# Residual tiles in the MLP staging pools, first up-projection weights prepared ahead, spill stores issued from GpSimd

A Trainium2 kernel in Tile, reviewed for correctness before it was run.

## The reference

~~~python
import math
import jax, jax.numpy as jnp
from jax import lax
import numpy as np
D_MODEL = 1024
BATCH = 1
SEQ = 1024
DEPTH = 1
D_MIX = D_MODEL
POOL_WINDOWS = (2, 4, 8, 16)
POOL_GROUPS = len(POOL_WINDOWS)
POOL_CH = 64
POOL_WIDTH = POOL_GROUPS * POOL_CH
MAX_WIN = max(POOL_WINDOWS)
HGRN_WIDTH = D_MIX - POOL_WIDTH
HGRN_HEAD_DIM = 128
HGRN_HEADS = HGRN_WIDTH // HGRN_HEAD_DIM
CHUNK = 64
D_FF = 4 * D_MODEL
RMS_EPS = 1e-5
IN_WIDTH = POOL_WIDTH + 4 * HGRN_WIDTH
kernel_name = "hymba_pool_hgrn2_hybrid"
def rms_norm(x, g, eps=RMS_EPS):
    xf = x.astype(jnp.float32)
    y = xf * lax.rsqrt(jnp.mean(xf * xf, axis=-1, keepdims=True) + eps)
    return (y * g.astype(jnp.float32)).astype(x.dtype)
def pool_mixer(u, w, scale):
    B, S, _ = u.shape
    uf = u.astype(jnp.float32)
    c = jnp.cumsum(uf, axis=1)
    cp = jnp.pad(c, ((0, 0), (MAX_WIN, 0), (0, 0)))
    t = jnp.arange(S)
    groups = []
    for gi, win in enumerate(POOL_WINDOWS):
        lo, hi = gi * POOL_CH, (gi + 1) * POOL_CH
        win_sum = c[:, :, lo:hi] - cp[:, MAX_WIN - win:MAX_WIN - win + S, lo:hi]
        cnt = jnp.minimum(t + 1, win).astype(jnp.float32)[None, :, None]
        groups.append(win_sum / cnt - uf[:, :, lo:hi])
    p = jnp.stack(groups, axis=2)
    y = jnp.einsum('bsgc,gcd->bsgd', p, w.astype(jnp.float32)).reshape(B, S, POOL_WIDTH)
    return (y * scale.astype(jnp.float32)).astype(u.dtype)
def _to_chunks(t, B, S):
    return t.reshape(B, S // CHUNK, CHUNK, HGRN_HEADS, HGRN_HEAD_DIM).transpose(1, 0, 3, 2, 4)
def hgrn2_mixer(q_raw, f_raw, i_raw, g_raw, lb, norm_g):
    B, S, _ = q_raw.shape
    z = f_raw.astype(jnp.float32)
    lbf = lb.astype(jnp.float32)
    log_f = jnp.logaddexp(jnp.log(lbf), jnp.log1p(-lbf) + jax.nn.log_sigmoid(z))
    k = (1.0 - lbf) * jax.nn.sigmoid(-z)
    q = jax.nn.silu(q_raw.astype(jnp.float32))
    v = i_raw.astype(jnp.float32)
    qc, kc, vc, fc = (_to_chunks(a, B, S) for a in (q, k, v, log_f))
    causal = jnp.tril(jnp.ones((CHUNK, CHUNK), dtype=bool))[None, None, :, :, None]
    def chunk_step(state, inp):
        qb, kb, vb, lfb = inp
        b = jnp.cumsum(lfb, axis=2)
        diff = jnp.where(causal, b[:, :, :, None, :] - b[:, :, None, :, :], -jnp.inf)
        scores = jnp.einsum('bhtk,bhsk,bhtsk->bhts', qb, kb, jnp.exp(diff))
        o = (jnp.einsum('bhts,bhsv->bhtv', scores, vb)
             + jnp.einsum('bhtk,bhkv->bhtv', qb * jnp.exp(b), state))
        b_last = b[:, :, -1:, :]
        new_state = (jnp.exp(b_last[:, :, 0, :])[..., None] * state
                     + jnp.einsum('bhsk,bhsv->bhkv', kb * jnp.exp(b_last - b), vb))
        return new_state, o
    s0 = jnp.zeros((B, HGRN_HEADS, HGRN_HEAD_DIM, HGRN_HEAD_DIM), jnp.float32)
    _, o = lax.scan(chunk_step, s0, (qc, kc, vc, fc))
    o = o.transpose(1, 0, 3, 2, 4).reshape(B, S, HGRN_HEADS, HGRN_HEAD_DIM)
    o = o * lax.rsqrt(jnp.mean(o * o, axis=-1, keepdims=True) + RMS_EPS)
    o = o.reshape(B, S, HGRN_WIDTH) * norm_g.astype(jnp.float32)
    o = o * jax.nn.silu(g_raw.astype(jnp.float32))
    return o.astype(q_raw.dtype)
def setup_inputs(seed: int = 0) -> dict:
    key = jax.random.key(seed)
    ks = jax.random.split(key, 12)
    f32 = jnp.float32
    x = jax.random.normal(ks[0], (BATCH, SEQ, D_MODEL), f32)
    norm_mix_g = 1.0 + 0.05 * jax.random.normal(ks[1], (DEPTH, D_MODEL), f32)
    w_in = jax.random.normal(ks[2], (DEPTH, D_MODEL, IN_WIDTH), f32) * D_MODEL ** -0.5
    pool_w = jax.random.normal(ks[3], (DEPTH, POOL_GROUPS, POOL_CH, POOL_CH), f32) * POOL_CH ** -0.5
    pool_scale = 1.0 + 0.1 * jax.random.normal(ks[4], (DEPTH, POOL_WIDTH), f32)
    hgrn_lb_logits = 0.5 * jax.random.normal(ks[5], (DEPTH, HGRN_WIDTH), f32)
    hgrn_norm_g = 1.0 + 0.05 * jax.random.normal(ks[6], (DEPTH, HGRN_WIDTH), f32)
    w_out = jax.random.normal(ks[7], (DEPTH, D_MIX, D_MODEL), f32) * D_MIX ** -0.5
    norm_mlp_g = 1.0 + 0.05 * jax.random.normal(ks[8], (DEPTH, D_MODEL), f32)
    w_up = jax.random.normal(ks[9], (DEPTH, D_MODEL, D_FF), f32) * D_MODEL ** -0.5
    w_down = jax.random.normal(ks[10], (DEPTH, D_FF, D_MODEL), f32) * D_FF ** -0.5
    final_norm_g = 1.0 + 0.05 * jax.random.normal(ks[11], (D_MODEL,), f32)
    return {"x": x, "norm_mix_g": norm_mix_g, "w_in": w_in, "pool_w": pool_w,
            "pool_scale": pool_scale, "hgrn_lb_logits": hgrn_lb_logits,
            "hgrn_norm_g": hgrn_norm_g, "w_out": w_out, "norm_mlp_g": norm_mlp_g,
            "w_up": w_up, "w_down": w_down, "final_norm_g": final_norm_g}
def reference(x, norm_mix_g, w_in, pool_w, pool_scale, hgrn_lb_logits, hgrn_norm_g,
              w_out, norm_mlp_g, w_up, w_down, final_norm_g):
    lb_cum = jnp.cumsum(jax.nn.softmax(hgrn_lb_logits.astype(jnp.float32), axis=0), axis=0)
    lower_bounds = lb_cum - lb_cum[0:1]
    splits = [POOL_WIDTH + j * HGRN_WIDTH for j in range(4)]
    for l in range(DEPTH):
        h = rms_norm(x, norm_mix_g[l])
        u = h @ w_in[l]
        u_pool, q_raw, f_raw, i_raw, g_raw = jnp.split(u, splits, axis=-1)
        y_pool = pool_mixer(u_pool, pool_w[l], pool_scale[l])
        y_hgrn = hgrn2_mixer(q_raw, f_raw, i_raw, g_raw, lower_bounds[l], hgrn_norm_g[l])
        x = x + jnp.concatenate([y_pool, y_hgrn], axis=-1) @ w_out[l]
        h2 = rms_norm(x, norm_mlp_g[l])
        x = x + jnp.square(jax.nn.relu(h2 @ w_up[l])) @ w_down[l]
    return rms_norm(x, final_norm_g)
_drawn_inputs = setup_inputs
def setup_inputs(seed=0):
    import zlib
    import numpy as np
    out = dict(_drawn_inputs(seed))
    spreads = {}
    factors = {}
    for name, (base, spread) in spreads.items():
        noise = np.random.default_rng([zlib.crc32(name.encode()), seed]).standard_normal(out[name].shape)
        drawn = base * np.exp(spread * noise) if base else spread * noise
        out[name] = __import__('jax').numpy.asarray(drawn.astype(out[name].dtype))
    for name, factor in factors.items():
        out[name] = (out[name] * factor).astype(out[name].dtype)
    return out
~~~

## The kernel before

This version passed the check below.

Parts that the change does not touch are left out, as marked.

~~~python
from contextlib import ExitStack
import numpy as np
import concourse.bass as bass
import concourse.tile as tile
from concourse import mybir
from concourse.masks import make_identity
from concourse._compat import with_exitstack
F32 = mybir.dt.float32
F32R = mybir.dt.float32r
BF16 = mybir.dt.bfloat16
U8 = mybir.dt.uint8
AF = mybir.ActivationFunctionType
ALU = mybir.AluOpType
P = 128
S = 1024
D = 1024
NT = S // P
KT = D // P
POOL_W = 256
HW = 768
NH = 6
D_FF = 4096
EPS = 1e-5
WINDOWS = (2, 4, 8, 16)
PAD = 16
FILL = 160
MIXED_AT = 3
LAGS = {"start": 9, "near": (3, 0), "level": 4, "64": 3, "keys": 3, "updates": 1, "output": 6}
WARM_UP = 14
MIX_ORDER = (2, 3, 4, 5, 6, 0, 1, 7)
LEVELS = (1, 2, 4, 8, 16, 32)
FIRST_ORDER = (1, 2, 5, 6, 3, 7, 4)
ORDER = (1, 5, 6, 3, 7, 2, 4)
DOWN_ORDER = (1, 5, 3, 6, 7, 2, 4)
UP_GROUPS = D_FF // (4 * P)
DOWN_GROUPS = UP_GROUPS // 2
# ... lines 37 to 64 left out
):
    nc = tc.nc
    pe, act, dve, pool = nc.tensor, nc.scalar, nc.vector, nc.gpsimd
    const = ctx.enter_context(tc.tile_pool(name="const", bufs=1))
    small = ctx.enter_context(tc.tile_pool(name="small", bufs=4))
    filler = ctx.enter_context(tc.tile_pool(name="filler", bufs=1))
    filler.tile([P, FILL], U8, name="filler")
    big = ctx.enter_context(tc.tile_pool(name="big", bufs=4))
    psd = tc.alloc_tile_pool(name="psd", bufs=3, space=bass.MemoryType.PSUM)
    pss = tc.alloc_tile_pool(name="pss", bufs=2, space=bass.MemoryType.PSUM)
    psm = tc.alloc_tile_pool(name="psm", bufs=3, space=bass.MemoryType.PSUM)
    def dense_ps(name):
        return psd.tile([P, 512], F32, tag="dense", name=name)
    def score_ps(name):
        return pss.tile([P, 512], F32, tag="score", name=name)
    def misc_ps(name):
        return psm.tile([P, 512], F32, tag="misc", name=name)
    ident = const.tile([P, P], F32, name="ident")
    make_identity(nc, ident)
    nhalf = const.tile([P, NT], F32, name="nhalf")
    pool.memset(nhalf, -0.5)
    junk = const.tile([P, 512], BF16, name="junk")
    def bcast_row(row, name):
        t = const.tile([P, D], F32, tag="gb", name=name)
        nc.sync.dma_start(t, row.partition_broadcast(P))
        return t
    def split(hi, lo, src):
        act.copy(hi, src)
        dve.tensor_tensor(out=lo, in0=src, in1=hi.bitcast(F32), op=ALU.subtract)
# ... lines 94 to 98 left out
    def rstd_of(ss, n, width, small, name):
        ms = small.tile([P, n], F32, tag="ms", name=f"ms_{name}")
        dve.tensor_scalar(ms, ss, 1.0 / width, EPS, op0=ALU.mult, op1=ALU.add)
        r = small.tile([P, n], F32, tag="rstd", name=f"rstd_{name}")
        pool.tensor_tensor(out=r, in0=ms, in1=nhalf[:, :n], op=ALU.pow)
        return r
    def transposed(src, hi, lo, col, name):
        for b in range(2):
            pt = misc_ps(f"pt_{name}_{b}")
# ... lines 108 to 111 left out
    def big_pair(name):
        return [
            tuple(big.tile([P, KT, 512], F32R, tag="big", name=f"{name}_{part}{h}") for part in ("hi", "lo"))
# ... lines 115 to 117 left out
    wring["split"] += [ctx.enter_context(tc.tile_pool(name="wsplit", bufs=4))]
    wraw = tc.alloc_tile_pool(name="wraw", bufs=2)
    wring["raw"] += [wraw]
    def load_w(src, shape, name, queue=nc.sync):
        n = wring["n"]
        wring["n"] += 1
        raw = wring["raw"][n % len(wring["raw"])].tile([P, *shape], F32, tag="raw", name=f"raw_{name}")
        queue.dma_start(raw, src)
        pool_ = wring["split"][n % len(wring["split"])]
        hi = pool_.tile([P, *shape], F32R, tag="whi", name=f"whi_{name}")
        lo = pool_.tile([P, *shape], F32R, tag="wlo", name=f"wlo_{name}")
# ... lines 129 to 132 left out
    mixp = tc.alloc_tile_pool(name="mixp", bufs=NH, side="right")
    mix = [None] * KT
    with ExitStack() as pa:
        cmix = pa.enter_context(tc.tile_pool(name="cmix", bufs=1))
        dmask = cmix.tile([P, 32], U8, name="dmask")
        lmask = cmix.tile([P, len(LEVELS) * 2, NT // 2, 32], U8, name="lmask")
        ones = cmix.tile([P, 32], F32, name="ones")
        pconst = cmix.tile([P, 2, PAD + 1], F32, name="pconst")
        g1 = cmix.tile([P, KT], F32, name="g1")
        pscale = cmix.tile([P, 2], F32, name="pscale")
        hg = cmix.tile([P, NH], F32, name="hg")
        lbl = cmix.tile([P, NH], F32, name="lbl")
        lb = cmix.tile([P, NH], F32, name="lb")
        om = cmix.tile([P, NH], F32, name="om")
        pw = cmix.tile([P, 2, P], F32, name="pw")
        ha = pa.enter_context(tc.tile_pool(name="ha", bufs=2))
        HALF = S // 2
# ... lines 150 to 164 left out
        warm = small.tile([P, 1], F32, tag="ss", name="warm")
# ... lines 166 to 171 left out
        def load_xt(h, b, tag, bufs=2):
            t = ha.tile([P, 2, HALF], F32, tag=tag, name=f"xt_{h}_{b}", bufs=bufs)
            nc.sync.dma_start(t, x_t_v[:, 2 * b:2 * b + 2, h * HALF:(h + 1) * HALF])
            return t
        def load_rows(i):
            t = ha.tile([P, D], F32, tag=("T", "Kn")[i % 2], name=f"xn_{i}", bufs=1)
            nc.sync.dma_start(t, x[0, i * P:(i + 1) * P, :])
            return t
        scores = ha.tile([P, NT, P], F32, name="scores", tag="scores", bufs=1)
# ... lines 181 to 184 left out
        rms_col = const.tile([P, NT], F32, name="rms_col")
        rms_row = const.tile([P, S], F32, tag="gb", name="rms_row")
        def split_xt(t, h, b):
            for e in range(2):
                j = 2 * b + e
                hi, lo = hT[h][0][:, j, :], hT[h][1][:, j, :]
                act.activation(hi, t[:, e, :], AF.Copy, scale=g1[:, j:j + 1])
                dve.scalar_tensor_tensor(
                    out=lo, in0=t[:, e, :], scalar=g1[:, j:j + 1], in1=hi.bitcast(F32), op0=ALU.mult, op1=ALU.subtract
                )
        def row_scales(h, tiles):
            ss = small.tile([P, 4], F32, tag="sso", name=f"ssx_{h}")
            for i, t in enumerate(tiles):
                squares = ha.tile([P, D], BF16, tag="pair", name=f"squares_{h}_{i}", bufs=3)
                act.activation(squares, t, AF.Square, accum_out=ss[:, i:i + 1])
            ms = small.tile([P, 4], F32, tag="ms", name=f"msx_{h}")
            dve.tensor_scalar(ms, ss, 1.0 / D, EPS, op0=ALU.mult, op1=ALU.add)
            r = rms_col[:, 4 * h:4 * h + 4]
            pool.tensor_tensor(out=r, in0=ms, in1=nhalf[:, :4], op=ALU.pow)
            rb = ha.tile([P, 4, P], F32, tag="pair", name=f"rb_{h}", bufs=3)
# ... lines 205 to 209 left out
        def finish(work):
            while True:
                try:
                    next(work)
                except StopIteration as end:
                    return end.value
        def dense_V(pair, ws, i):
            if i == 0:
                for hd in (2 * pair, 2 * pair + 1):
                    vts[hd] = ha.tile([P, NT, P], F32, tag="V", name=f"V_{hd}", bufs=3)
# ... lines 220 to 233 left out
        def scaled_V(pair, ps, i):
            for hd in range(2):
                for e in range(2):
# ... lines 237 to 239 left out
                    )
        def col_tile(c0, name):
            return load_w(w_in_v[:, :, c0:c0 + P], [KT, P], name)
        def dense_T(dst, w, h, name):
            ps = dense_ps(f"ps_{name}_{h}")
# ... lines 245 to 257 left out
        def forget(f, k, w, h, hd):
# ... lines 259 to 262 left out
            dve.tensor_scalar(k, k, om[:, hd:hd + 1], None, op0=ALU.mult)
            pool.tensor_scalar(f, f, om[:, hd:hd + 1], lb[:, hd:hd + 1], op0=ALU.mult, op1=ALU.add)
        def head_tiles(hd):
            return [ha.tile([P, S], F32, tag=tag, name=f"{tag}_{hd}") for tag in "QFK"]
        def gate_input(hd):
            return ha.tile([P, S], F32, tag="G", name=f"g_{hd}", bufs=1)
# ... lines 269 to 272 left out
        xts, xns, w0 = {}, [], []
        for b, tag in enumerate("QQKK"):
            xts[0, b] = load_xt(0, b, tag)
            split_xt(xts[0, b], 0, b)
            if b < 2:
                c0 = V0
                w0.append(load_w(w_in_v[:, 4 * b:4 * b + 4, c0:c0 + 256], [4, 256], f"v0_{b}"))
        xns = [load_rows(i) for i in range(4)]
        wq = q_weights(0)
        wf = f_weights(0)
        for b, tag in enumerate("FFGS"):
            xts[1, b] = load_xt(1, b, tag, 2 if tag == "F" else 1)
            split_xt(xts[1, b], 1, b)
        xns += [load_rows(i) for i in range(4, NT)]
        pool.memset(ones, 1.0)
        mraw = ha.tile([P, len(LEVELS) * 2 + 1, 32], mybir.dt.int32, tag="Kn", name="mraw", bufs=1)
        nc.sync.dma_start(mraw, masks_in)
        nc.sync.dma_start(pconst, pool_const)
        nc.sync.dma_start(pscale, pool_scale)
        nc.sync.dma_start(hg, hgrn_norm_g)
        nc.sync.dma_start(lbl, hgrn_lb_logits)
        for k in range(2):
            for e in range(2):
                nc.sync.dma_start(pw[e * 64:(e + 1) * 64, k, e * 64:(e + 1) * 64], pool_w[0, 2 * k + e])
        for li in range(0, 2 * len(LEVELS), 2):
            act.copy(lmask[:, li:li + 2], mraw[:, li:li + 2, None, :].to_broadcast([P, 2, NT // 2, 32]))
        act.copy(dmask, mraw[:, 2 * len(LEVELS), :])
        mx = small.tile([P, NH], F32, tag="lbt", name="lb_shift")
        dve.tensor_tensor(out=mx, in0=lbl, in1=lbl, op=ALU.subtract)
        ex = small.tile([P, NH], F32, tag="lbt", name="lb_exp")
        act.activation(ex, mx, AF.Exp)
        rc = small.tile([P, NH], F32, tag="lbt", name="lb_rcp")
        dve.reciprocal(rc, ex)
        sm = small.tile([P, NH], F32, tag="lbt", name="lb_soft")
        dve.tensor_tensor(out=sm, in0=ex, in1=rc, op=ALU.mult)
        dve.tensor_tensor(out=lb, in0=sm, in1=sm, op=ALU.subtract)
        dve.tensor_scalar(om, lb, -1.0, 1.0, op0=ALU.mult, op1=ALU.add)
        q, f, k = head_tiles(0)
        for h in range(2):
# ... lines 312 to 315 left out
            row_scales(h, xns[4 * h:4 * h + 4])
            for e, ps in enumerate(vps):
                scaled_V(0, ps, 4 * h + 2 * e)
            finish(first_q)
            finish(forget(f, k, wf, h, 0))
        def column_sums(ps, terms, cols):
            for g in range(4):
                pe.matmul(ps[g * 32:(g + 1) * 32, cols], ones, terms[:, :, g, :], start=True, stop=True)
        def hgrn(hd, q, f, k, vt):
            sc = scores
            d0 = ha.tile([P, S], F32, tag="pair", name=f"d0_{hd}", bufs=3)
            dve.tensor_tensor(out=d0, in0=q, in1=k, op=ALU.mult)
            dve.tensor_tensor(out=q, in0=q, in1=f, op=ALU.mult)
            d1 = ha.tile([P, HALF], F32, tag="pair", name=f"d1_{hd}", bufs=3)
# ... lines 330 to 332 left out
            dec = ha.tile([P, S], F32, tag="T", name=f"dec_{hd}", bufs=1)
# ... lines 334 to 350 left out
            for li, m in enumerate(LEVELS[1:], 1):
                if m > 2:
                    t_m, off = deepen(q, k, t_m, dec, off, m // 2)
                kq = ha.tile([P, 2, HALF], F32, tag="pair", name=f"kq_{hd}_{m}", bufs=3)
# ... lines 355 to 359 left out
                for c in range(NT // 2):
                    for g in range(2):
                        pe.matmul(
                            strided(ps[g * 64:(g + 1) * 64], c * 32, [(128, 2), (1, 32)]),
                            ks[:, c * P + g * 64:c * P + (g + 1) * 64], qs[:, :, c, g * 32:(g + 1) * 32],
                            start=True, stop=True,
                        )
                for g in range(2):
# ... lines 368 to 377 left out
            for i in (0, 4, 1, 5, 2, 6, 3, 7):
                a = i // 4 * 64
                pe.matmul(
                    ps[a:a + 64, i * 64:(i + 1) * 64], k[:, i * P + a:i * P + a + 64],
                    q[:, i * P + 64 - a:i * P + P - a], start=True, stop=True,
                )
            act.copy(sc[:64, :4, 64:], ps[:64, :256].rearrange("p (c t) -> p c t", c=4))
            act.copy(sc[64:, 4:, :64], ps[64:, 256:].rearrange("p (c t) -> p c t", c=4))
            t_m, off = deepen(q, k, t_m, dec, off, 64)
            kn = ha.tile([P, NT, P], F32, tag="Kn", name=f"kn_{hd}", bufs=1)
            st = ha.tile([P, NT, P], F32, tag="S", name=f"st_{hd}", bufs=1)
# ... lines 389 to 397 left out
            for b in range(2):
                pu = misc_ps(f"pu_{hd}_{b}")
                for c in range(4 - b):
                    i = 4 * b + c
                    pe.matmul(pu[:, c * P:(c + 1) * P], kn[:, i, :], vt[:, i, :], start=True, stop=True)
                pus.append(pu)
            for c in range(NT - 1):
                i, nxt = storage_tile(c), storage_tile(c + 1)
                u = pus[i // 4][:, (i % 4) * P:(i % 4 + 1) * P]
                if c == 0:
                    dve.tensor_copy(st[:, nxt, :], u)
                else:
                    dve.scalar_tensor_tensor(
                        out=st[:, nxt, :], in0=st[:, i, :], scalar=t_m[:, i:i + 1], in1=u, op0=ALU.mult, op1=ALU.add,
                    )
            yield LAGS["output"]
            on = ha.tile([P, NT, P], F32, tag="Kn", name=f"on_{hd}", bufs=1)
            for b in range(2):
                po = misc_ps(f"po_{hd}_{b}")
                for c in range(4):
                    i = 4 * b + c
                    pe.matmul(po[:, c * P:(c + 1) * P], sc[:, i, :], vt[:, i, :], start=True, stop=i == 0)
                    if i:
                        pe.matmul(po[:, c * P:(c + 1) * P], q[:, i * P:(i + 1) * P], st[:, i, :], start=False, stop=True)
                ss = small.tile([P, 4], F32, tag="sso", name=f"sso_{hd}_{b}")
                for c in range(4):
# ... lines 424 to 430 left out
        def deepen(q, k, t_m, dec, off, m):
            n = S // (2 * m)
            dve.tensor_tensor(out=queries(q, m), in0=queries(q, m), in1=sibling(t_m, False, m), op=ALU.mult)
            dve.tensor_tensor(out=keys(k, m), in0=keys(k, m), in1=sibling(t_m, True, m), op=ALU.mult)
            tv = t_m.rearrange("p (n two) -> p n two", two=2)
            nxt = dec[:, off:off + n]
            dve.tensor_tensor(out=nxt, in0=tv[:, :, 0], in1=tv[:, :, 1], op=ALU.mult)
            return nxt, off + n
        def mixed(hd, on, gate):
            t = mixp.tile([P, S], F32, tag="mix", name=f"mix_{2 + hd}")
# ... lines 441 to 449 left out
        def by_chunk(ap, h):
            v = ap.rearrange("p (c two t) -> p c two t", two=2, t=P)[:, :, h, :]
            return v[:, :, ::-1] if h else v
        def pool_input(kt):
            u = ha.tile([P, S], F32, tag="GQ"[kt], name=f"u_{kt}", bufs=1 + kt)
# ... lines 455 to 457 left out
            wins = [ha.tile([P, S], F32, tag=tag, name=f"win{tag}_{kt}") for tag in "KF"]
            prev = u
            for lev in range(2 * kt + 2):
                sh = 1 << lev
                w = wins[lev % 2]
                dve.tensor_copy(w[:, :sh], prev[:, :sh])
                dve.tensor_tensor(out=w[:, sh:], in0=prev[:, sh:], in1=prev[:, :S - sh], op=ALU.add)
                prev = w
            for e in range(2):
# ... lines 467 to 474 left out
        def pool_output(kt, u):
            t = ha.tile([P, S], F32, tag="V", name=f"mix_{kt}", bufs=3)
            for b in range(2):
                ps = misc_ps(f"psp_{kt}_{b}")
                pe.matmul(ps, pw[:, kt, :], u[:, b * 512:(b + 1) * 512], start=True, stop=True)
                for h in range(2):
                    c0 = h * 512 + b * 256
                    dve.tensor_scalar(
                        t[:, c0:c0 + 256].rearrange("p (c t) -> p c t", t=P), by_chunk(ps, h),
                        pscale[:, kt:kt + 1], None, op0=ALU.mult,
                    )
            mix[kt] = t
        def beside(hd):
            if hd + 1 < NH:
# ... lines 489 to 495 left out
                if hd % 2 == 1:
                    pair = (hd + 1) // 2
                    vw = v_weights(pair)
                    for i in range(0, NT, 2):
                        ps = yield from dense_V(pair, vw, i)
                        scaled_V(pair, ps, i)
            else:
                u0 = yield from pool_input(0)
                u1 = yield from pool_input(1)
# ... lines 505 to 511 left out
        with tc.manual_schedule(engines={mybir.EngineType.PE}):
# ... lines 513 to 531 left out
            mixed(NH - 1, on, gates[NH - 1])
        def row_block(src, r0, n, c0, name):
            return load_w(src[r0 * P:(r0 + n) * P, c0:c0 + 512].rearrange("(j p) c -> p j c", p=P), [n, 512], name)
        ws = [None] * (KT // 2)
        for j in MIX_ORDER[:-1:2]:
            ws[j // 2] = row_block(w_out[0], j // 2 * 2, 2, 0, f"wo_0_{j // 2}")
        mT = big_pair("mT")
        for h in range(2):
            for j in MIX_ORDER:
                split(mT[h][0][:, j, :], mT[h][1][:, j, :], mix[j][:, h * 512:(h + 1) * 512])
    mixp.release()
    for pool_ in (psm, pss, psd):
        pool_.release()
    psb = ctx.enter_context(tc.tile_pool(name="psb", bufs=8, space=bass.MemoryType.PSUM, reuse_waits="tile"))
    big2 = ctx.enter_context(tc.tile_pool(name="big2", bufs=3, side="right", reuse_waits="tile"))
    def bank(name):
        return psb.tile([P, 512], F32, tag="bank", name=name)
    def pair_of(pool_, name):
        t = pool_.tile([P, 2, 4, 512], F32R, tag="big", name=name)
        return t[:, 0], t[:, 1]
    def spill(shape, name):
        return dram.tile(shape, F32, name=name, tag=name)
    dram = ctx.enter_context(tc.tile_pool(name="dram", bufs=1, space=bass.MemoryType.DRAM))
    def sub(out_, a, b):
        dve.tensor_tensor(out=out_, in0=a, in1=b, op=ALU.subtract)
    def add(out_, a, b):
        dve.tensor_tensor(out=out_, in0=a, in1=b, op=ALU.add)
    ctx.enter_context(tc.manual_schedule(engines={mybir.EngineType.PE}))
    x_mid = [spill([P, D], f"x_mid{i}") for i in range(NT)]
    with ExitStack() as pb:
        xb = pb.enter_context(tc.tile_pool(name="xb", bufs=NT, reuse_waits="tile"))
        quadp = pb.enter_context(tc.tile_pool(name="quadp", bufs=4, reuse_waits="tile"))
        g2 = bcast_row(norm_mlp_g, "g2")
        xs = {}
        for i in range(NT):
            xs[i, 0] = xb.tile([P, 512], F32, tag="x", name=f"xl_{i}")
        wo1 = [pair_of(big2, f"wo_1_{b}") for b in range(2)]
        for b in range(2):
            raw = quadp.tile([P, 4, 512], F32, tag="quad", name=f"raw_wo_1_{b}")
            nc.sync.dma_start(raw, w_out[0][4 * b * P:(4 * b + 4) * P, 512:].rearrange("(j p) c -> p j c", p=P))
            for i in range(4 * b, 4 * b + 4):
                nc.sync.dma_start(xs[i, 0], x[0, i * P:(i + 1) * P, :512])
            for e in range(2):
                ks = slice(2 * e, 2 * e + 2)
                split(wo1[b][0][:, ks], wo1[b][1][:, ks], raw[:, ks])
        def out_weight(dh, j):
            hi, lo = wo1[j // 4] if dh else ws[j // 2]
            e = j % 4 if dh else j % 2
            return hi[:, e, :], lo[:, e, :]
        def rstd_of_parts(parts, name):
            for n, ss in enumerate(parts):
                t = small.tile([P, 1], F32, tag="part", name=f"ms{n}_{name}", bufs=8)
                if n == 0:
                    dve.tensor_scalar(t, ss, 1.0 / D, EPS, op0=ALU.mult, op1=ALU.add)
                else:
                    dve.scalar_tensor_tensor(out=t, in0=ss, scalar=1.0 / D, in1=ms, op0=ALU.mult, op1=ALU.add)
                ms = t
            r = small.tile([P, 1], F32, tag="rstd", name=f"rstd_{name}")
            pool.tensor_tensor(out=r, in0=ms, in1=nhalf[:, :1], op=ALU.pow)
            return r
        quad = {k: quadp.tile([P, 4, 512], F32, tag="quad", name=f"quad_{k[0]}{k[1]}") for k in ((0, 1), (1, 0), (0, 0), (1, 1))}
        sss = [small.tile([P, 2], F32, tag="ss2", name=f"ss2_{i}", bufs=8) for i in range(NT)]
        def rows_out(i, dh, ps):
            xh, cs = xs[i, dh], slice(dh * 512, (dh + 1) * 512)
            add(xh, ps, xh)
            act.activation(junk, xh, AF.Square, accum_out=sss[i][:, dh:dh + 1])
            nc.sync.dma_start(x_mid[i][:, cs], xh)
        def rows_normed(i):
            r = rstd_of_parts([sss[i][:, e:e + 1] for e in range(2)], f"n2_{i}")
            for dh in range(2):
                cs = slice(dh * 512, (dh + 1) * 512)
                dve.scalar_tensor_tensor(out=hns[i][:, cs], in0=xs[i, dh], scalar=r, in1=g2[:, cs], op0=ALU.mult, op1=ALU.mult)
        def mlp_input(i):
            for dh in range(2):
                pt = bank(f"pt_h2_{i}_{dh}")
                for j in range(4):
# ... lines 608 to 610 left out
        h2 = {}
        def operand(n, pool_, src):
            h2[n] = pair_of(pool_, f"h2op_{n}")
            split(*h2[n], src)
        def mixed_blocks(i):
            b11, b12, b21, b22 = (quad[k][:, :, i % 4 * P:(i % 4 + 1) * P] for k in ((0, 0), (0, 1), (1, 0), (1, 1)))
            sub(b11, b12, b11)
            split(*(t[:, :, i % 4 * P:(i % 4 + 1) * P] for t in h2[5]), b11)
            sub(b11, b22, b11)
            sub(b12, b22, b12)
            sub(b21, b21, b11)
        def product_out(step, dh):
            pso = {i: bank(f"ps_o_{dh}_{i}") for i in step}
            for n, j in enumerate(MIX_ORDER):
                for i in step:
                    m, c = mT[i // 4], i % 4 * P
# ... lines 627 to 631 left out
        his = [wring["split"][0].tile([P, D], F32, tag="whi", name=f"hn_{n}") for n in range(2)]
        los = [wring["split"][0].tile([P, 2, 512], F32, tag="wlo", name=f"xr_{n}") for n in range(2)]
        hns = {i: his[i % 2] for i in range(NT)}
        for i in range(NT):
            xs[i, 1] = los[i % 4 // 2][:, i % 2]
        for i in range(NT):
            nc.sync.dma_start(xs[i, 1], x[0, i * P:(i + 1) * P, 512:])
            product_out([i], 1)
            rows_normed(i)
            if i:
                mlp_input(i - 1)
            if i == 4:
                operand(1, big, quad[0, 0])
                operand(2, big, quad[1, 0])
                h2[5] = pair_of(big2, "h2op_5")
            if i > 4:
                mixed_blocks(i - 1)
        hid_out = [{n: spill([P, 4, 512], f"hid{n}_{g}") for n in range(1, 8)} for g in range(DOWN_GROUPS)]
        def up_weights(g, rawps):
            w = {}
            for (dk, fh), rawp in zip(((0, 0), (1, 0), (0, 1), (1, 1)), rawps):
                t = rawp.tile([P, 4, 256], F32, tag="raw", name=f"raw_wu_{g}_{fh}{dk}")
                c0 = (2 * g + fh) * 256
                nc.sync.dma_start(t, w_up_v[:, 4 * dk:4 * dk + 4, c0:c0 + 256])
                w[fh, dk] = t
            return w
        def up_product(g, n, src, ps, fresh):
            pool_ = wring["split"][0]
            hi = pool_.tile([P, 4, 256], F32R, tag="whi", name=f"whi_wu_{g}_{n}")
            lo = pool_.tile([P, 4, 256], F32R, tag="wlo", name=f"wlo_wu_{g}_{n}")
            split(hi, lo, src)
            for e in range(2):
                fc = slice(e * P, (e + 1) * P)
                for k in range(4):
                    mm3(
                        ps[e], (hi[:, k, fc], lo[:, k, fc]), (h2[n][0][:, k, :], h2[n][1][:, k, :]),
                        fresh and k == 0, k == 3, not fresh,
                    )
                yield e
        def up_banks(g, key):
            return [bank(f"ps_u{key}_{g}_{e}") for e in range(2)]
        w_first = up_weights(0, [wraw, wraw])
        first = {"a": up_banks(0, "a"), "b": up_banks(0, "b")}
        for n, key, dk in ((1, "a", 0), (2, "b", 1)):
            for _ in up_product(0, n, w_first[0, dk], first[key], True):
                pass
            if n == 1:
                mlp_input(7)
                mixed_blocks(7)
        operand(6, big, quad[0, 0])
        operand(3, big, quad[1, 1])
        operand(7, big2, quad[0, 1])
        operand(4, big2, quad[1, 0])
    with ExitStack() as pc:
        rawp = pc.enter_context(tc.tile_pool(name="rawp", bufs=2, reuse_waits="tile"))
        sums = pc.enter_context(tc.tile_pool(name="sums", bufs=2, reuse_waits="tile"))
        hq = pc.enter_context(tc.tile_pool(name="hq", bufs=8, reuse_waits="tile"))
        def up_group(g, order):
            if g:
                w = up_weights(g, [wraw, wraw, rawp, rawp])
                banks = {}
            else:
                w = dict(w_first)
                for fh, dk in ((1, 0), (1, 1)):
                    w[fh, dk] = t = rawp.tile([P, 4, 256], F32, tag="raw", name=f"raw_wu_{g}_{fh}{dk}")
                    nc.sync.dma_start(t, w_up_v[:, 4 * dk:4 * dk + 4, fh * 256:(fh + 1) * 256])
                banks = dict(first)
            s, c = {}, {}
            store, at = hid_out[g // 2], slice(g % 2 * 2, g % 2 * 2 + 2)
            def weights(n):
                if n == 5:
                    s[0] = sums.tile([P, 4, 256], F32, tag="sum", name=f"wsum_{g}")
                    add(s[0], w[1, 0], w[1, 1])
                elif n == 6:
                    sub(s[0], s[0], w[0, 0])
                elif n == 3:
                    sub(s[0], w[0, 1], s[0])
                elif n == 7:
                    s[1] = sums.tile([P, 4, 256], F32, tag="sum", name=f"wdif_{g}")
                    sub(s[1], w[0, 0], w[1, 0])
                return {1: w[0, 0], 2: w[0, 1], 3: s.get(0), 4: w[1, 1], 5: s.get(0), 6: s.get(0), 7: s.get(1)}[n]
            def quarter(name):
                return hq.tile([P, 2, 512], F32, tag="hq", name=f"{name}_{g}")
            def relu2(t):
                dve.scalar_tensor_tensor(out=t, in0=t, scalar=0.0, in1=t, op0=ALU.max, op1=ALU.mult)
            def keep(n, t):
                nc.sync.dma_start(store[n][:, at, :], t)
            def sums_out(n, e, ps):
                q = {1: 11, 2: 11, 5: 22, 7: 22, 6: 12, 3: 12, 4: 21}[n]
                if e == 0 and n in (1, 5, 6, 4):
                    c[q] = quarter(f"h{q}")
                if n in (1, 5, 6):
                    act.copy(c[q][:, e, :], ps)
                elif n == 4:
                    act.activation(c[q][:, e, :], ps, AF.Relu)
                    dve.tensor_tensor(out=c[q][:, e, :], in0=ps, in1=c[q][:, e, :], op=ALU.mult)
                else:
                    add(c[q][:, e, :], ps, c[q][:, e, :])
                    if e:
                        relu2(c[q])
            for n in order:
                key = {1: "a", 6: "a", 7: "a", 4: "a", 5: "c", 3: "c", 2: "b"}[n]
                if g == 0 and n in (1, 2):
                    for e in range(2):
                        sums_out(n, e, banks[key][e])
                else:
                    fresh = key not in banks
                    if fresh:
                        banks[key] = up_banks(g, key)
                    for e in up_product(g, n, weights(n), banks[key], fresh):
                        sums_out(n, e, banks[key][e])
                if n in (2, 7, 4):
                    keep({2: 1, 7: 4, 4: 2}[n], c[{2: 11, 7: 22, 4: 21}[n]])
                if n == order[-2]:
                    s3 = quarter("hs3")
                    sub(s3, c[11], c[12])
                    keep(7, s3)
                    add(c[12], c[12], c[22])
                    keep(5, c[12])
                    s2 = quarter("hs2")
                    sub(s2, c[12], c[11])
                    keep(6, s2)
            s4 = quarter("hs4")
            sub(s4, c[21], s2)
            keep(3, s4)
        for g in range(UP_GROUPS):
            up_group(g, ORDER if g else FIRST_ORDER)
    wraw.release()
    w_down_v = w_down[0].rearrange("(g h e p) d -> p g h e d", p=P, h=2, e=2)
    with ExitStack() as pd:
        hraw = pd.enter_context(tc.tile_pool(name="hraw", bufs=3, reuse_waits="tile"))
        big3 = pd.enter_context(tc.tile_pool(name="big3", bufs=2, reuse_waits="tile"))
        gf = bcast_row(final_norm_g[None, :], "gf")
        places = [big, big, big, big2, big2, big, big2]
        xs, sss = [None] * NT, [[] for _ in range(NT)]
        def squares(i, cs, name):
            ss = small.tile([P, 1], F32, tag="ss3", name=f"ss3_{i}_{name}", bufs=16)
            act.activation(junk[:, :cs.stop - cs.start], xs[i][:, cs], AF.Square, accum_out=ss)
            sss[i].append(ss)
        def final_scale(i, dh, y):
            cs = slice(dh * 512, (dh + 1) * 512)
            dve.tensor_tensor(out=y[:, cs], in0=xs[i][:, cs], in1=gf[:, cs], op=ALU.mult)
        def final_rows(i, y):
            r = rstd_of_parts(sss[i], f"n3_{i}")
            for h in range(2):
                cs = slice(h * 512, (h + 1) * 512)
                if h:
                    act.mul(y[:, cs], y[:, cs], r)
                else:
                    dve.scalar_tensor_tensor(out=y[:, cs], in0=xs[i][:, cs], scalar=r, in1=gf[:, cs], op0=ALU.mult, op1=ALU.mult)
                (nc.sync, act)[h].dma_start(out[0, i * P:(i + 1) * P, cs], y[:, cs])
        def load_group(g):
            w, held = [], []
            for h in range(2):
                pool_ = big3 if g else places.pop(0)
                held.append(pool_)
                t = pool_.tile([P, 4, D], F32, tag="big", name=f"raw_wd_{g}_{h}")
                for e in range(2):
                    nc.sync.dma_start(t[:, 2 * e:2 * e + 2, :], w_down_v[:, 2 * g + e, h])
                w.append(t)
            return w, held
        def weights(w, n):
            w11, w12, w21, w22 = (t[:, :, s * 512:(s + 1) * 512] for t in w for s in range(2))
            if n == 5:
                sub(w11, w12, w11)
            elif n == 6:
                sub(w12, w22, w12)
                sub(w22, w22, w11)
            elif n == 4:
                sub(w21, w21, w22)
            return {1: w11, 2: w21, 3: w22, 4: w21, 5: w11, 6: w22, 7: w12}[n]
        def operands(g, n):
            if n == DOWN_ORDER[0]:
                groups[g] = load_group(g)
                if g == 0:
                    for i in range(NT):
                        xs[i] = wring["split"][0].tile([P, D], F32, tag=("whi", "wlo")[i % 2], name=f"x_{i}")
                        nc.sync.dma_start(xs[i], x_mid[i])
            raw = hraw.tile([P, 4, 512], F32, tag="hraw", name=f"hraw_{g}_{n}")
            nc.sync.dma_start(raw, hid_out[g][n])
            pools = [places.pop(0) for _ in range(2)]
            a = pair_of(pools[0], f"hop_{g}_{n}")
            split(*a, raw)
            b = pair_of(pools[1], f"wdop_{g}_{n}")
            split(*b, weights(groups[g][0], n))
            return pools, a, b
        groups, banks, ys, scales, finals = {}, {}, {}, [], []
        products = [(g, n) for g in range(DOWN_GROUPS) for n in DOWN_ORDER]
        ahead = operands(*products[0])
        for at, (g, n) in enumerate(products):
            last = g == DOWN_GROUPS - 1
            pools, a, b = ahead
            if at + 1 < len(products):
                ahead = operands(*products[at + 1])
            if last and n == DOWN_ORDER[-2]:
                for i in scales:
                    final_scale(i, 1, ys[i])
            key = "y" if n in (5, 3) else "z" if n == 2 else "x"
            fresh = (g, key) not in banks
            if fresh:
                banks[g, key] = [bank(f"ps_d{key}_{g}_{e}") for e in range(4)]
            for e in range(4):
                ps, tc_ = banks[g, key][e], slice(e * P, (e + 1) * P)
                for k in range(4):
                    mm3(ps, (a[0][:, k, tc_], a[1][:, k, tc_]), (b[0][:, k, :], b[1][:, k, :]), fresh and k == 0, k == 3, not fresh)
                for i, dh in {1: [(e, 0)], 5: [(e + 4, 1)], 3: [(e, 1)], 6: [(e, 1)], 7: [(e + 4, 1)], 2: [(e, 0)], 4: [(e + 4, 0)]}[n]:
                    cs = slice(dh * 512, (dh + 1) * 512)
                    add(xs[i][:, cs], ps, xs[i][:, cs])
                    if last and n in (6, 7, 2, 4):
                        squares(i, cs, dh)
                        ys[i] = groups[g][0][i // 4][:, i % 4, :]
                        if n in (6, 7):
                            scales.append(i)
                        else:
                            finals.append(i)
                            if len(finals) > 1:
# ... lines 848 to 852 left out
_INS = [
# ... lines 854 to 856 left out
_BY_COLUMN = ["norm_mix_g", "pool_scale", "hgrn_lb_logits", "hgrn_norm_g"]
_OUTS = [((1, S, D), "float32")]
def _constants():
    s, col = np.arange(P)[:, None], np.arange(32)[None, :]
    masks = np.zeros((P, 2 * len(LEVELS) + 1, 32), np.int32)
    for li, m in enumerate(LEVELS):
        for odd in range(2):
            masks[:, 2 * li + odd, :] = s // m == 2 * ((s // 64 * 32 + col) // m) + odd
    masks[:, -1, :] = s % 32 == col
    pc = np.zeros((P, 2, PAD + 1), np.float32)
    for kt in range(2):
        for e in range(2):
            win = WINDOWS[2 * kt + e]
            pc[e * 64:(e + 1) * 64, kt, :PAD] = win / np.minimum(np.arange(PAD) + 1, win)
            pc[e * 64:(e + 1) * 64, kt, PAD] = 1.0 / win
    return {"masks": masks, "pool_const": pc}
def kernel(**inputs):
    import concourse.bacc as _bacc
# ... lines 875 to 886 left out
    for name, a in {**given, **_constants()}.items():
        arrays[f"in_{name}_dram"] = a
        args.append(nc.dram_tensor(f"in_{name}_dram", a.shape, _mybir.dt.from_np(a.dtype), kind="ExternalInput").ap())
    for i, (shape, dtype) in enumerate(_OUTS):
        dt = _mybir.dt.from_np(np.dtype(dtype))
        args.append(nc.dram_tensor(f"out_{i}_dram", shape, dt, kind="ExternalOutput").ap())
# ... lines 893 to 897 left out
~~~

## The change

The pools `rawp` and `sums` are opened before the output projection. Their slots first hold the left half of the residual rows and later the up-projection weights, so the separate `xb` pool goes away. The first group's remaining weights can then load early, and the weight splits for products 1, 2, 5 and 6 are made ahead of the matmuls that use them. Stores of `x_mid` and of the hidden sums move to the GpSimd queue so that they do not sit among the loads on sync.

~~~diff
--- before.py
+++ after.py
@@ -557,15 +557,17 @@
     def add(out_, a, b):
         dve.tensor_tensor(out=out_, in0=a, in1=b, op=ALU.add)
     ctx.enter_context(tc.manual_schedule(engines={mybir.EngineType.PE}))
     x_mid = [spill([P, D], f"x_mid{i}") for i in range(NT)]
+    rawp = tc.alloc_tile_pool(name="rawp", bufs=2, reuse_waits="tile")
+    sums = tc.alloc_tile_pool(name="sums", bufs=2, reuse_waits="tile")
     with ExitStack() as pb:
-        xb = pb.enter_context(tc.tile_pool(name="xb", bufs=NT, reuse_waits="tile"))
         quadp = pb.enter_context(tc.tile_pool(name="quadp", bufs=4, reuse_waits="tile"))
         g2 = bcast_row(norm_mlp_g, "g2")
         xs = {}
-        for i in range(NT):
-            xs[i, 0] = xb.tile([P, 512], F32, tag="x", name=f"xl_{i}")
+        for n, (pool_, tag) in enumerate(((rawp, "raw"), (rawp, "raw"), (sums, "sum"), (sums, "sum"))):
+            t = pool_.tile([P, 2, 512], F32, tag=tag, name=f"xl_{n}")
+            xs[2 * n, 0], xs[2 * n + 1, 0] = t[:, 0], t[:, 1]
         wo1 = [pair_of(big2, f"wo_1_{b}") for b in range(2)]
         for b in range(2):
             raw = quadp.tile([P, 4, 512], F32, tag="quad", name=f"raw_wo_1_{b}")
             nc.sync.dma_start(raw, w_out[0][4 * b * P:(4 * b + 4) * P, 512:].rearrange("(j p) c -> p j c", p=P))
@@ -594,9 +596,9 @@
         def rows_out(i, dh, ps):
             xh, cs = xs[i, dh], slice(dh * 512, (dh + 1) * 512)
             add(xh, ps, xh)
             act.activation(junk, xh, AF.Square, accum_out=sss[i][:, dh:dh + 1])
-            nc.sync.dma_start(x_mid[i][:, cs], xh)
+            nc.gpsimd.dma_start(x_mid[i][:, cs], xh)
         def rows_normed(i):
             r = rstd_of_parts([sss[i][:, e:e + 1] for e in range(2)], f"n2_{i}")
             for dh in range(2):
                 cs = slice(dh * 512, (dh + 1) * 512)
@@ -646,21 +648,32 @@
                 h2[5] = pair_of(big2, "h2op_5")
             if i > 4:
                 mixed_blocks(i - 1)
         hid_out = [{n: spill([P, 4, 512], f"hid{n}_{g}") for n in range(1, 8)} for g in range(DOWN_GROUPS)]
-        def up_weights(g, rawps):
-            w = {}
-            for (dk, fh), rawp in zip(((0, 0), (1, 0), (0, 1), (1, 1)), rawps):
-                t = rawp.tile([P, 4, 256], F32, tag="raw", name=f"raw_wu_{g}_{fh}{dk}")
-                c0 = (2 * g + fh) * 256
-                nc.sync.dma_start(t, w_up_v[:, 4 * dk:4 * dk + 4, c0:c0 + 256])
-                w[fh, dk] = t
-            return w
-        def up_product(g, n, src, ps, fresh):
+        def up_raw(g, fh, dk, rawp):
+            t = rawp.tile([P, 4, 256], F32, tag="raw", name=f"raw_wu_{g}_{fh}{dk}")
+            c0 = (2 * g + fh) * 256
+            nc.sync.dma_start(t, w_up_v[:, 4 * dk:4 * dk + 4, c0:c0 + 256])
+            return t
+        def up_weights(g, n, w, s):
+            if n == 5:
+                s[0] = sums.tile([P, 4, 256], F32, tag="sum", name=f"wsum_{g}")
+                add(s[0], w[1, 0], w[1, 1])
+            elif n == 6:
+                sub(s[0], s[0], w[0, 0])
+            elif n == 3:
+                sub(s[0], w[0, 1], s[0])
+            elif n == 7:
+                s[1] = sums.tile([P, 4, 256], F32, tag="sum", name=f"wdif_{g}")
+                sub(s[1], w[0, 0], w[1, 0])
+            src = {1: w[0, 0], 2: w[0, 1], 3: s.get(0), 4: w.get((1, 1)), 5: s.get(0), 6: s.get(0), 7: s.get(1)}[n]
             pool_ = wring["split"][0]
             hi = pool_.tile([P, 4, 256], F32R, tag="whi", name=f"whi_wu_{g}_{n}")
             lo = pool_.tile([P, 4, 256], F32R, tag="wlo", name=f"wlo_wu_{g}_{n}")
             split(hi, lo, src)
+            return hi, lo
+        def up_product(n, weights, ps, fresh):
+            hi, lo = weights
             for e in range(2):
                 fc = slice(e * P, (e + 1) * P)
                 for k in range(4):
                     mm3(
@@ -669,54 +682,41 @@
                     )
                 yield e
         def up_banks(g, key):
             return [bank(f"ps_u{key}_{g}_{e}") for e in range(2)]
-        w_first = up_weights(0, [wraw, wraw])
-        first = {"a": up_banks(0, "a"), "b": up_banks(0, "b")}
-        for n, key, dk in ((1, "a", 0), (2, "b", 1)):
-            for _ in up_product(0, n, w_first[0, dk], first[key], True):
+        w_first, s_first, split_first, first = {}, {}, {}, {}
+        for fh, dk, pool_ in ((0, 0, wraw), (0, 1, wraw), (1, 0, rawp), (1, 1, rawp)):
+            w_first[fh, dk] = up_raw(0, fh, dk, pool_)
+        for n in (1, 2, 5):
+            split_first[n] = up_weights(0, n, w_first, s_first)
+        for n, key in ((1, "a"), (2, "b")):
+            first[key] = up_banks(0, key)
+            for _ in up_product(n, split_first[n], first[key], True):
                 pass
             if n == 1:
                 mlp_input(7)
                 mixed_blocks(7)
         operand(6, big, quad[0, 0])
+        split_first[6] = up_weights(0, 6, w_first, s_first)
         operand(3, big, quad[1, 1])
         operand(7, big2, quad[0, 1])
         operand(4, big2, quad[1, 0])
     with ExitStack() as pc:
-        rawp = pc.enter_context(tc.tile_pool(name="rawp", bufs=2, reuse_waits="tile"))
-        sums = pc.enter_context(tc.tile_pool(name="sums", bufs=2, reuse_waits="tile"))
         hq = pc.enter_context(tc.tile_pool(name="hq", bufs=8, reuse_waits="tile"))
         def up_group(g, order):
             if g:
-                w = up_weights(g, [wraw, wraw, rawp, rawp])
-                banks = {}
+                w = {(fh, dk): up_raw(g, fh, dk, pool_) for fh, dk, pool_ in ((0, 0, wraw), (0, 1, wraw), (1, 0, rawp), (1, 1, rawp))}
+                banks, s, ready = {}, {}, {}
             else:
-                w = dict(w_first)
-                for fh, dk in ((1, 0), (1, 1)):
-                    w[fh, dk] = t = rawp.tile([P, 4, 256], F32, tag="raw", name=f"raw_wu_{g}_{fh}{dk}")
-                    nc.sync.dma_start(t, w_up_v[:, 4 * dk:4 * dk + 4, fh * 256:(fh + 1) * 256])
-                banks = dict(first)
-            s, c = {}, {}
+                w, banks, s, ready = w_first, dict(first), s_first, split_first
+            c = {}
             store, at = hid_out[g // 2], slice(g % 2 * 2, g % 2 * 2 + 2)
-            def weights(n):
-                if n == 5:
-                    s[0] = sums.tile([P, 4, 256], F32, tag="sum", name=f"wsum_{g}")
-                    add(s[0], w[1, 0], w[1, 1])
-                elif n == 6:
-                    sub(s[0], s[0], w[0, 0])
-                elif n == 3:
-                    sub(s[0], w[0, 1], s[0])
-                elif n == 7:
-                    s[1] = sums.tile([P, 4, 256], F32, tag="sum", name=f"wdif_{g}")
-                    sub(s[1], w[0, 0], w[1, 0])
-                return {1: w[0, 0], 2: w[0, 1], 3: s.get(0), 4: w[1, 1], 5: s.get(0), 6: s.get(0), 7: s.get(1)}[n]
             def quarter(name):
                 return hq.tile([P, 2, 512], F32, tag="hq", name=f"{name}_{g}")
             def relu2(t):
                 dve.scalar_tensor_tensor(out=t, in0=t, scalar=0.0, in1=t, op0=ALU.max, op1=ALU.mult)
             def keep(n, t):
-                nc.sync.dma_start(store[n][:, at, :], t)
+                nc.gpsimd.dma_start(store[n][:, at, :], t)
             def sums_out(n, e, ps):
                 q = {1: 11, 2: 11, 5: 22, 7: 22, 6: 12, 3: 12, 4: 21}[n]
                 if e == 0 and n in (1, 5, 6, 4):
                     c[q] = quarter(f"h{q}")
@@ -737,9 +737,10 @@
                 else:
                     fresh = key not in banks
                     if fresh:
                         banks[key] = up_banks(g, key)
-                    for e in up_product(g, n, weights(n), banks[key], fresh):
+                    weights = ready[n] if n in ready else up_weights(g, n, w, s)
+                    for e in up_product(n, weights, banks[key], fresh):
                         sums_out(n, e, banks[key][e])
                 if n in (2, 7, 4):
                     keep({2: 1, 7: 4, 4: 2}[n], c[{2: 11, 7: 22, 4: 21}[n]])
                 if n == order[-2]:
@@ -755,8 +756,10 @@
             sub(s4, c[21], s2)
             keep(3, s4)
         for g in range(UP_GROUPS):
             up_group(g, ORDER if g else FIRST_ORDER)
+    sums.release()
+    rawp.release()
     wraw.release()
     w_down_v = w_down[0].rearrange("(g h e p) d -> p g h e d", p=P, h=2, e=2)
     with ExitStack() as pd:
         hraw = pd.enter_context(tc.tile_pool(name="hraw", bufs=3, reuse_waits="tile"))
~~~

## The check

The check is the build for the chip, then a run in the instruction-level simulator with its race detector on. The run must end, and the outputs must be finite and agree with the reference within bounds. The ways it can end:

A. it passes
B. a data race: two accesses to the same memory (SBUF, PSUM or DRAM) that nothing orders, a PSUM bank conflict among them
C. a semaphore race: a wait that different increments can meet, or an increment or clear that is not ordered with a wait and can change what the wait sees
D. deadlock or hang: instructions wait on each other for ever, whether the build finds the cycle, the simulator stops, or the run times out
E. NaN or inf turns up in an output or on the way
F. wrong values: finite, but they differ from the reference by more than the check allows
G. a read of memory that was never written or still holds another tile's data, or an access out of bounds
H. the build refuses the kernel: no space, an operand or instruction that the hardware rules do not allow, or a check of the builder such as low-precision accumulation
I. the chip stops the program with an error

## The review, before the run

**Space and pool order.** `xb` held 8 x 2 KiB per partition. `rawp` and `sums` hold 2 x 4 + 2 x 4 = 16 KiB in the same place, just above `wraw`. `quadp` and later `hq` (32 KiB each) keep their offsets, so neither phase's peak changes. Release order is `quadp`, `hq`, `sums`, `rawp`, `wraw`, which is last in, first out. `alloc_tile_pool` is now given `reuse_waits`. Elsewhere it takes `side` just as `tile_pool` does, so it very probably accepts this argument too.

**Residual tiles.** `xl_0..3` are `[P, 2, 512]`, the same 4 KiB as `[P, 4, 256]`. Rows 0–3 sit in `rawp` and rows 4–7 in `sums`. Each half is loaded by its own DMA before `add(xh, ps, xh)`, and nothing reads a whole tile. The last readers are `rows_normed(i)` and the `x_mid` store, both earlier in the code than `up_raw(0, 1, 0, rawp)` and `wsum_0`. A new tile in a slot waits for every accessor of the old one, the GpSimd store included.

**Split slots, the tightest count.** `wsplit` has four slots each of `whi` and `wlo`.
- After the `ws` tiles go, `hn_0` and `hn_1` take two `whi` slots, and products 1 and 2 take the others.
- Product 5's split needs a fifth. `hn_0` serves even rows and is last read by `mlp_input(6)`, which runs in the `i == 7` trip before any first-group product. Its slot therefore comes free without help from later code.
- Product 6's split comes after `mlp_input(7)`, so `hn_1` or product 1's slot is available.
- For `wlo`, `xr_0` ends with row 5 and `xr_1` with row 7, both earlier.
- No PE instruction in its manual order waits for a slot that only a later PE instruction frees. No deadlock was found.

**In-place weight sums.** `s[0]` becomes w10+w11, is split for 5, then `sub(s[0], s[0], w[0, 0])` and is split for 6. The write after read is on one tile and is tracked. Product 5 uses its own `hi, lo` copy, so the overwrite does no harm. `s_first` passes into `up_group(0)`, where 3 continues from the value left by 6. That matches `FIRST_ORDER = (1, 2, 5, 6, 3, 7, 4)`. `wdif_0` takes the other `sums` slot.

**Raw weights.** The (fh, dk) to pool mapping equals the old `zip` order, with the same `c0`. `w_first` holds all four blocks before the first `up_weights` call, so `w[0, 1]` cannot be missing.

**PSUM.** `up_banks(0, "b")` moves after `mlp_input(7)`, but slots go at first write and the order of first writes is unchanged. Start flags and accumulation over `a`, `b` and `c` are the same.

**GpSimd stores.** Sources and destinations are F32, so there is no cast, and neither side is PSUM. `x_mid` and `hid_out` are DRAM pool tiles, so the sync loads in the last phase wait for the stores. `keep(5, c[12])` and the other in-place users of quarters are ordered by tile tracking. Each store has only about 128 to 256 row runs. In the last phase the pools total 64+48+32+24+32 = 200 KiB plus constants. That sits just under the 208 KiB the Trainium skill's SBUF page leaves after the descriptor scratch, so the ring space appears to be reserved.

**Names.** `weights` inside `up_group` is now a local and does not collide with the later `def weights(w, n)`. The loop variable `pool_` is not captured by any visible closure. No visible user of `xb` remains.

**Numerics.** The operations and their order within each sum are unchanged.

The place that deserves the least trust is product 5's split, taken while `hn_1` and `xr_1` are still live. The count closes with one slot each.

A 91%, B 2%, C 1%, D 2%, E 0.5%, F 1%, G 0.5%, H 1.5%, I 0.5%.
Forecast: A

## The result

The version passed the check. It also gave the right result on a Trainium2 chip.

## Which parts matter

Each of these was run through the same check:

- the change without its part at lines 682 to 687 (from `operand(3, big, quad[1, 1])`) of the kernel before: was refused by the build ("AssertionError: Pool already released /   line 898, in kernel: kernel_body(tc, *args) /   line 761, in kernel_body: sums.release()")

## Why

**Pool ownership.** The wider pools come from `rawp = tc.alloc_tile_pool(name="rawp", bufs=2, reuse_waits="tile")` and its `sums` twin, and they end at `sums.release()`, `rawp.release()`, `wraw.release()`. That is the reverse of the opening order.

The change also deletes the two `pc.enter_context(...)` lines that used to bind the same names. This is the one part that a run with a part left out decides. With the hunk from `operand(3, big, quad[1, 1])` undone, the build stopped with "AssertionError: Pool already released" at `sums.release()`.

The code explains it. The old lines rebind `sums` and `rawp` to pools owned by `pc`, the `with` block releases those pools on exit, and the explicit call then releases `sums` a second time. The names `sums` and `rawp` would then no longer reach the pools opened earlier.

**Residual slots.** `xl_0` and `xl_1` fill both `rawp` slots, and `xl_2` and `xl_3` fill both `sums` slots. The next tiles there are the two fh = 1 blocks of `w_first`, then `wsum_0` and, in `up_group(0)`, `wdif_0`.

All of these come after the row loop in code order. The last uses of the residual rows, `rows_normed(i)` and the `x_mid` store, come before. So each waiter stands behind its holder, and no holder needs a later tile.

**Split slots.** The `whi` first writes after the four `ws` tiles run `hn_0`, `hn_1`, then products 1, 2, 5 and 6. Product 5 is the fifth and needs a slot back. `hn_0` holds the even rows, and its last reader is `mlp_input(6)`, called in the trip `i == 7` through `mlp_input(i - 1)`. That is before any first-group product in the manual PE order.

For `wlo`, the tile `xr_0` holds rows 0, 1, 4 and 5 by `los[i % 4 // 2]`, so it is finished after row 5. Product 6's split comes after `mlp_input(7)` and also after product 1's matmuls. A split whose slot is freed only by a matmul that stands, in the PE order, behind a matmul waiting for that split would close a cycle. That arrangement was not run.

**In-place sums.** `s[0]` is w10+w11 for product 5 and is then overwritten by `sub(s[0], s[0], w[0, 0])` for product 6, before product 5's matmuls. This is safe because `up_weights` calls `split(hi, lo, src)` at once and the matmuls take their weights from `hi, lo`, not from `s[0]`. Tracking on the tile orders the overwrite behind the split.

`up_group(0)` takes `s_first`, so product 3 continues from product 6's value, as `FIRST_ORDER` demands. An empty dictionary there would fail on `s[0]` while the kernel is traced (not run).

**Stores on GpSimd.** `x_mid` and `hid_out` are tiles of the `dram` pool, so the later sync loads wait for the stores through dependency tracking. No ordering of these loads behind the stores was lost by leaving the sync queue, because the Trainium skill's page "DMA: Bandwidth & Descriptors" says that a shared queue does not order a DMA that reads what an earlier one wrote. Only the completion semaphore does. The data is F32 on both sides.

**Not settled.** The one run without a part concerns pool ownership only. The slot and ordering arguments above rest on the code and on the clean pass. Some lines of `product_out`, and perhaps the left-half products, are not printed.

## On a chip

The reported run on a Trainium2 chip gave the right result, so correctness was seen there too, as far as that run goes. How fast it is stays open: the Trainium skill's page "SBUF — State Buffer" says that descriptor generation on GpSimd can be held up while VectorE runs a 2-port mode, and nothing shown times the stores that moved to that queue.

## The review in hindsight

The forecast was right. The step it trusted least was the slot count for product 5's split: "Its slot therefore comes free without help from later code." It placed the last reader of `hn_0` before the first-group products and so answered the deadlock question for that split.

There is a small inconsistency. The review says `xr_1` ends with row 7, "both earlier", and then calls product 5's split the doubtful place because it is "taken while `hn_1` and `xr_1` are still live". By `rows_normed(7)`, which precedes the split in code, `xr_1` has had its last read in code order. Of the two, only `hn_1` still has a reader later in the code, `mlp_input(7)`. The error was on the cautious side.

"Release order is `quadp`, `hq`, `sums`, `rawp`, `wraw`" was correct, but the review did not say that it depends on the deleted `pc.enter_context` lines. The run with a part left out shows that this deletion is needed. The doubt whether `alloc_tile_pool` takes `reuse_waits` was settled by the build.

## What to carry to other kernels

When a pool moves from a `with` block to a wider scope, check that the old opening is gone and that each name reaches its `release()` still bound to the pool opened there; a leftover rebinding was refused here as a second release. When a store moves to another DMA queue, look for the completion wait between it and the later load that reads what it wrote, since a shared queue never gave that order.
